# A change to a kernel

A Trainium2 kernel in Tile. Each change is traced through the code before it is run; then its result is given, and at the end why.

## The inputs

From the reference program:

~~~python
D_MODEL = 1024
BATCH = 1
SEQ = 256
DEPTH = 1
CHUNK = 64
Q_BLOCK = 2 * CHUNK
HEAD_DIM = 64
CONV_CH = 256
CONV_W = 3
SB_HEADS = 6
FOX_HEADS = 6
SB_DIM = SB_HEADS * HEAD_DIM
FOX_DIM = FOX_HEADS * HEAD_DIM
D_MIX = CONV_CH + SB_DIM + FOX_DIM
D_IN = 3 * CONV_CH + 3 * SB_DIM + 3 * FOX_DIM + FOX_HEADS
N_MOD = 6
N_EXPERTS = 32
TOP_K = 4
D_EXPERT = D_MODEL
SWIGLU_ALPHA = 1.702
SWIGLU_LIMIT = 7.0
EPS = 1e-6
kernel_name = 'hybrid_conv_stickbreak_fox_moe_adaln'
_drawn_inputs = setup_inputs
def setup_inputs(seed: int = 0) -> dict:
    key = jax.random.key(seed)
    ks = jax.random.split(key, 24)
    nrm = jax.random.normal
    f32 = jnp.float32
    L, D, E = DEPTH, D_MODEL, N_EXPERTS
    return {
        'x': nrm(ks[0], (BATCH, SEQ, D), f32),
        'c': nrm(ks[1], (BATCH, D), f32),
        'norm1_g': 1.0 + 0.05 * nrm(ks[2], (L, D), f32),
        'w_ada': 0.5 * D ** -0.5 * nrm(ks[3], (L, D, N_MOD * D), f32),
        'b_ada': 0.02 * nrm(ks[4], (L, N_MOD * D), f32),
        'w_in': D ** -0.5 * nrm(ks[5], (L, D, D_IN), f32),
        'conv_w': CONV_W ** -0.5 * nrm(ks[6], (L, CONV_W, CONV_CH), f32),
        'sb_q_g': 1.0 + 0.05 * nrm(ks[7], (L, HEAD_DIM), f32),
        'sb_k_g': 1.0 + 0.05 * nrm(ks[8], (L, HEAD_DIM), f32),
        'fox_q_g': 1.0 + 0.05 * nrm(ks[9], (L, HEAD_DIM), f32),
        'fox_k_g': 1.0 + 0.05 * nrm(ks[10], (L, HEAD_DIM), f32),
        'fox_f_b': 2.0 + 0.5 * nrm(ks[11], (L, FOX_HEADS), f32),
        'out_norm_g': 1.0 + 0.05 * nrm(ks[12], (L, D_MIX), f32),
        'w_out': D_MIX ** -0.5 * nrm(ks[13], (L, D_MIX, D), f32),
        'norm2_g': 1.0 + 0.05 * nrm(ks[14], (L, D), f32),
        'router_w': D ** -0.5 * nrm(ks[15], (L, D, E), f32),
        'router_b': 0.01 * nrm(ks[16], (L, E), f32),
        'w_mlp1': D ** -0.5 * nrm(ks[17], (L, E, D, 2 * D_EXPERT), f32),
        'b_mlp1': 0.01 * nrm(ks[18], (L, E, 2 * D_EXPERT), f32),
        'w_mlp2': D_EXPERT ** -0.5 * nrm(ks[19], (L, E, D_EXPERT, D), f32),
        'b_mlp2': 0.01 * nrm(ks[20], (L, E, D), f32),
    }
def setup_inputs(seed=0):
    import zlib
    import numpy as np
    out = dict(_drawn_inputs(seed))
    spreads = {}
    factors = {'sb_q_g': 5.896,
     'sb_k_g': 6.644,
     'fox_q_g': 6.262,
     'fox_k_g': 5.046,
     'router_b': 3.484,
     'b_mlp1': 28.214,
     'b_mlp2': 34.867}
    for name, (base, spread) in spreads.items():
        noise = np.random.default_rng([zlib.crc32(name.encode()), seed]).standard_normal(out[name].shape)
        drawn = base * np.exp(spread * noise) if base else spread * noise
        out[name] = __import__('jax').numpy.asarray(drawn.astype(out[name].dtype))
    for name, factor in factors.items():
        out[name] = (out[name] * factor).astype(out[name].dtype)
    return out
~~~

## The kernel

This version passes the check below.

~~~python
import itertools
from contextlib import ExitStack, contextmanager, nullcontext
import concourse.bass as bass
import concourse.tile as tile
from concourse import mybir
from concourse.masks import make_identity
from concourse._compat import with_exitstack
F32 = mybir.dt.float32
F32R = mybir.dt.float32r
I32 = mybir.dt.int32
U32 = mybir.dt.uint32
AF = mybir.ActivationFunctionType
ALU = mybir.AluOpType
AX = mybir.AxisListType
PSUM = bass.MemoryType.PSUM
P = 128
D = 1024
KD = D // P
S = 256
NT = S // P
NE = 32
TOPK = 4
HD = 64
EPS = 1e-6
BIG = -1.0e30
BIGGEST = 3.4e38
CH = 2048
KINDS = {"l": 7, "h": 8, "x": 2, "c": 3}
RING = "lhhllccchlhhhxhhlllx"
CAP = 64
MORE = ((64, 32), (96, 64), (160, 64), (224, 32))
C_C, C_N1, C_N2, C_ON, C_CW, C_G = 0, 8, 16, 24, 32, 38
C_FB, C_RB, C_BC = 42, 48, 80
NP1 = 128
def bcast(ap, n):
    return ap.rearrange("p (a o) -> p a o", o=1).to_broadcast([ap.shape[0], ap.shape[1], n])
@with_exitstack
def trunk(ctx: ExitStack, tc: tile.TileContext, x_d, p1_d, p2_d, be_d, ada_d, win_d, wout_d, w1_d, w2_d, out_d):
    nc = tc.nc
    const = ctx.enter_context(tc.tile_pool(name="const", bufs=1))
    ring = ctx.enter_context(tc.tile_pool(name="ring", bufs=2))
    tmp = ctx.enter_context(tc.tile_pool(name="tmp", bufs=2))
    sm = ctx.enter_context(tc.tile_pool(name="sm", bufs=2))
    psA = ctx.enter_context(tc.tile_pool(name="psA", bufs=2, space=PSUM))
    psB = ctx.enter_context(tc.tile_pool(name="psB", bufs=2, space=PSUM))
    def big(kind, name):
        return ring.tile([P, CH], F32, tag=kind, bufs=KINDS[kind], name=name)
    def t2k(name, dtype=F32):
        return tmp.tile([P, 512], dtype, tag="t2", name=name)
    def t4o(name):
        return tmp.tile([P, 1024], F32, tag="o", bufs=1, name=name)
    def t1k(name, tag="aT"):
        return sm.tile([P, 256], F32, tag=tag, name=name)
    def pa(name):
        return psA.tile([P, 2, 512], F32, tag="A", name=name)
    def pj(name):
        return psB.tile([P, 512], F32, tag="J", name=name)
    def pb(name):
        return psB.tile([P, 512], F32, tag="B", name=name)
    last = []
    def mm(out, lhsT, rhs, start, stop):
        last[:] = [nc.tensor.matmul(out, lhsT, rhs, start=start, stop=stop, skip_group_check=True).ins]
    def turn(out, in_):
        last[:] = [nc.tensor.transpose(out, in_, ident).ins]
    def queue(*stages):
        for stage in stages:
            with tc.issue_after(last[0]) if last else nullcontext():
                stage()
    def mm3(out, lhsT, rhs, start, stop):
        for i, j in ((0, 0), (0, 1), (1, 0)):
            mm(out, lhsT[i].bitcast(F32R), rhs[j].bitcast(F32R), start and i + j == 0, stop and i == 1)
    def load(src, name, p=P, kind="l"):
        t = big(kind, name)[0:p, 0:src.shape[1]]
        nc.sync.dma_start(t, src)
        return t
    def split(t, name):
        hi, lo = big("h", f"{name}h"), big("h", f"{name}l")
        for i in range(2):
            cs = slice(i * CH // 2, (i + 1) * CH // 2)
            nc.scalar.copy(hi[:, cs].bitcast(F32R), t[:, cs])
            nc.vector.tensor_tensor(lo[:, cs].bitcast(F32R), t[:, cs], hi[:, cs], op=ALU.subtract)
        return hi, lo
    def view(pair, pattern, **kw):
        return tuple(t.rearrange(pattern, **kw) for t in pair)
    nc.scalar.preload_act_table_set("natural_log_exp_and_others")
    p1 = sm.tile([P, NP1], F32, tag="ox", name="p1")
    nc.scalar.dma_start(p1, p1_d)
    xr = const.tile([P, NT, D], F32, name="xr")
    nc.sync.dma_start(xr, x_d.rearrange("(t p) d -> p t d", p=P))
    fw, rw = t1k("fw"), t1k("rw")
    ident = const.tile([P, P], F32, name="ident")
    make_identity(nc, ident)
    one = const.tile([P, 1], F32, name="one")
    nc.vector.memset(one, 1.0)
    masks = big("c", "masks").rearrange("p (n c) -> p n c", c=P)
    nones, LT, NGE, zero, BD = (masks[:, i, :] for i in range(5))
    ONGT = masks[:, 5:7, :]
    NSB = masks[:, 7:10, :]
    NFX = masks[:, 10:13, :]
    ones = ONGT[:, 0, :]
    nc.vector.memset(ones, 1.0)
    nc.vector.memset(nones, -1.0)
    nc.vector.memset(zero, 0.0)
    def keep(out, src, fill, sign, op):
        nc.gpsimd.affine_select(out=out, in_=src, compare_op=op, fill=fill, base=0,
                                pattern=[[-sign, P]], channel_multiplier=sign)
    LE = sm.tile([P, P], F32, tag="ox", name="LE")
    keep(LE, ones, 0.0, -1, ALU.is_ge)
    keep(LT, ones, 0.0, -1, ALU.is_gt)
    keep(NGE, nones, 0.0, 1, ALU.is_ge)
    keep(ONGT[:, 1, :], ones, 0.0, 1, ALU.is_gt)
    GT = ONGT[:, 1, :]
    for t, sign, op in ((NSB, -1, ALU.is_gt), (NFX, 1, ALU.is_ge)):
        nc.vector.memset(t[:, 1, :], 0.0)
        for b in (0, 2):
            keep(t[:, b, :], zero, BIG, sign, op)
    nc.vector.memset(BD, 0.0)
    nc.vector.memset(BD[0:64, 0:64], 1.0)
    nc.vector.memset(BD[64:128, 64:128], 1.0)
    SELE = const.tile([P, NE], F32, name="SELE")
    for j in range(4):
        r = slice(32 * j, 32 * j + 32)
        nc.vector.tensor_copy(SELE[r, :], ident[r, r])
    SEL6 = SELE[:, 0:6]
    slots = const.tile([P, CAP + 32], F32, name="slots")
    iote = const.tile([P, NE], F32, name="iote")
    for t, base in ((slots, 1), (iote, 0)):
        n = t.shape[1]
        ints = t2k(f"iota{base}", I32)[:, 0:n]
        nc.gpsimd.iota(ints, pattern=[[1, n]], base=base, channel_multiplier=0)
        nc.vector.tensor_copy(t, ints)
    quarter = const.tile([P, 4], F32, name="quarter")
    nc.vector.memset(quarter, 0.0)
    for j in range(4):
        nc.vector.memset(quarter[32 * j:32 * j + 32, j:j + 1], 1.0)
    epsc = const.tile([P, 1], F32, name="epsc")
    nc.vector.memset(epsc, EPS)
    def rsqrt_mean(out, in_, n):
        nc.scalar.activation(out, in_, AF.Ln, scale=1.0 / n, bias=epsc)
        nc.scalar.activation(out, out, AF.Exp, scale=-0.5)
    hT2 = tuple(big("c", f"hT{i}").rearrange("p (k s) -> p k s", k=KD) for i in "hl")
    xn = big("x", "xn").rearrange("p (t d) -> p t d", t=NT)
    hT = big("x", "hT").rearrange("p (k s) -> p k s", k=KD)
    qkSB = big("x", "qkSB")
    v = big("x", "v").rearrange("p (t n) -> p t n", t=NT)
    ada, win, wout = {}, {}, {}
    order = "a0 a4 w0 a1 w6 a5 a2 a6 a3 a7 p0 w1 p1 w2 w3 w7 a8 a12 w4 a16 a9 w8 w5 a17 a10 a13 a11 w9 a14 a18 w10 a20 a15 w11 a19 a22 a23 a21 o1 o2 o3"
    for name in order.split():
        kind, c = name[0], int(name[1:])
        if kind == "p":
            nc.sync.dma_start((fw, rw)[c], p2_d[c])
        else:
            tiles, src = {"a": (ada, ada_d), "w": (win, win_d), "o": (wout, wout_d)}[kind]
            tiles[c] = load(src[c], name)
    b2 = const.tile([P, 256], F32, name="b2")
    nc.sync.dma_start(b2, be_d[:, 1024:1280])
    b1 = const.tile([P, 1024], F32, name="b1")
    b1_in = load(be_d[:, 0:1024], "b1in")
    SEL2 = const.tile([P, 64], F32, name="SEL2")
    for r in (slice(0, 64), slice(64, 128)):
        nc.vector.tensor_copy(SEL2[r, :].bitcast(F32R), ident[r, r])
    sel2 = SEL2.rearrange("p (q e) -> p q e", q=2)
    def split_biases():
        low = slice(64, 128)
        nc.scalar.copy(b1.bitcast(F32R), b1_in)
        nc.vector.tensor_tensor(b1[low, :].bitcast(F32R), b1_in[low, :], b1[low, :], op=ALU.subtract)
    silu = const.tile([P, KD], F32, name="silu")
    nc.scalar.activation(silu, p1[:, C_C:C_C + KD], AF.Exp, scale=-1.0)
    nc.vector.tensor_scalar(silu, silu, 1.0, None, op0=ALU.add)
    nc.vector.reciprocal(silu, silu)
    nc.vector.tensor_mul(silu, silu, p1[:, C_C:C_C + KD])
    silu_row = t4o("silurow")
    ps = pa("silurow").rearrange("p b n -> p (b n)")
    for k in range(KD):
        mm(ps[:, k * P:(k + 1) * P], silu[:, k:k + 1].to_broadcast([P, P]), ident, True, True)
    nc.scalar.copy(silu_row[:, 0:512], ps[:, 0:512])
    nc.vector.tensor_copy(silu_row[:, 512:D], ps[:, 512:D])
    mods = const.tile([P, 6, KD], F32, name="mods")
    bada = p1[:, C_BC:C_BC + 48].rearrange("p (m k) -> p m k", m=6)
    def mod(m, c):
        w = ada[4 * m + c].rearrange("p (i k) -> p i k", i=2)
        for i in range(2):
            k = 2 * c + i
            nc.vector.scalar_tensor_tensor(w[:, i], w[:, i], 1.0, silu_row, op0=ALU.mult, op1=ALU.mult,
                                           accum_out=mods[:, m, k:k + 1])
    def biased(m, n, c):
        cs = slice(2 * c, 2 * c + 2)
        nc.vector.tensor_tensor(mods[:, m:m + n, cs], mods[:, m:m + n, cs], bada[:, m:m + n, cs], op=ALU.add)
    def shift_scale(m, c, gain):
        biased(m, 2, c)
        cs = slice(2 * c, 2 * c + 2)
        nc.vector.scalar_tensor_tensor(mods[:, m + 1, cs], mods[:, m + 1, cs], 1.0, p1[:, gain + 2 * c:gain + 2 * c + 2],
                                       op0=ALU.add, op1=ALU.mult)
    def on_rows(ps, m, c):
        for i in range(2):
            mm(ps[:, i * P:(i + 1) * P], mods[:, m, 2 * c + i:2 * c + i + 1].to_broadcast([P, P]), ident, True, True)
    xn2 = const.tile([P, NT, D], F32, name="xn2")
    scratch = itertools.cycle((xn2[:, 0, :], xn2[:, 1, :]))
    for t in range(NT):
        ss = sm.tile([P, 1], F32, tag="ss", name=f"n1ss{t}")
        nc.scalar.activation(xn2[:, t, :], xr[:, t, :], AF.Square, accum_out=ss)
        rsqrt_mean(ss, ss, D)
        nc.vector.tensor_scalar(xn[:, t, :], xr[:, t, :], ss, None, op0=ALU.mult)
    t1, s1 = mods[:, 0, :], mods[:, 1, :]
    turned1 = {}
    def turn1(c):
        turned1[c] = pb(f"hTps{c}").rearrange("p (k s) -> p k s", k=2)
        for i in range(2):
            for t in range(NT):
                k = 2 * c + i
                turn(turned1[c][:, i, t * P:(t + 1) * P], xn[:, t, k * P:(k + 1) * P])
    def ada1(c):
        for m in range(2):
            mod(m, c)
        shift_scale(0, c, C_N1)
    def modulated1(c):
        for i in range(2):
            k = 2 * c + i
            tr = turned1[c][:, i, :]
            nc.vector.tensor_scalar(hT[:, k, :], tr, s1[:, k:k + 1], t1[:, k:k + 1], op0=ALU.mult, op1=ALU.add)
            nc.scalar.copy(hT2[0][:, k, :].bitcast(F32R), hT[:, k, :])
            nc.vector.tensor_tensor(hT2[1][:, k, :].bitcast(F32R), hT[:, k, :], hT2[0][:, k, :], op=ALU.subtract)
    gains = const.tile([P, 4], F32, name="gains")
    nc.vector.tensor_copy(gains, p1[:, C_G:C_G + 4])
    for j in (0, 2):
        nc.vector.tensor_scalar(gains[:, j:j + 1], p1[:, C_G + j:C_G + j + 1], HD ** -0.5, None, op0=ALU.mult)
    class Proj:
        def __init__(self, c, ps=None):
            self.c, self.ps = c, pj(f"pr{c}") if ps is None else ps
            self.w = view(split(win[c], f"win{c}"), "p (k n) -> p k n", k=KD)
            self.k = 0
        def steps(self, n=KD):
            a, b = (hT2, self.w) if 6 <= self.c <= 8 else (self.w, hT2)
            for k in range(self.k, self.k + n):
                for j in range(2):
                    mm3(self.ps[:, j * S:(j + 1) * S], [x[:, k, j * P:(j + 1) * P] for x in a], [x[:, k, :] for x in b],
                        k == 0 and j == 0, k == KD - 1)
            self.k += n
            return self.ps
    def proj(c):
        return Proj(c).steps()
    def v_cols(ps, c):
        at = (c - 6) * S
        nc.scalar.copy(v[:, :, at:at + S], ps.rearrange("p (t n) -> p t n", t=NT))
    def qk_norm(ps, i):
        sq = t2k(f"qksq{i}")
        nc.scalar.activation(sq, ps, AF.Square)
        ps2 = pb(f"qkss{i}")
        mm(ps2, BD, sq, True, True)
        rsqrt_mean(sq, ps2, HD)
        mixer, pair = i // 3, i % 3
        for j in range(2):
            nc.vector.scalar_tensor_tensor(qk[mixer][:, 2 * pair + j, :], ps[:, j * S:(j + 1) * S],
                                           gains[:, 2 * mixer + j:2 * mixer + j + 1],
                                           sq[:, j * S:(j + 1) * S], op0=ALU.mult, op1=ALU.mult)
    def two(t):
        return t[:, 0:768].rearrange("p (h s) -> p h s", h=2), t[:, 1024:1792].rearrange("p (h s) -> p h s", h=2)
    def sb_scores(pair):
        q, k = qk[0][:, 2 * pair, :], qk[0][:, 2 * pair + 1, :]
        ps = pa(f"sb{pair}")
        for blk in range(2):
            for j in range(2):
                r = slice(64 * j, 64 * j + 64)
                if blk == 0:
                    mm(ps[:, j, 0:256], k[r, 0:P], q[r, :], True, False)
                else:
                    mm(ps[:, j, 256:384], k[r, P:S], q[r, P:S], False, True)
        z = ps[:, :, 0:384]
        e, r = two(big("h", f"sbt{pair}"))
        nc.scalar.activation(e, z, AF.Abs)
        nc.scalar.activation(e, e, AF.Exp, scale=-1.0)
        nc.scalar.activation(e, e, AF.Ln, bias=1.0)
        nc.vector.scalar_tensor_tensor(r, z, 0.0, e, op0=ALU.max, op1=ALU.add)
        for b in (0, 2):
            blk_ = r[:, :, b * P:(b + 1) * P]
            nc.vector.tensor_mul(blk_, blk_, LT.rearrange("p (o s) -> p o s", o=1).to_broadcast([P, 2, P]))
        return ps, e, r
    def sb_weights(ps, e, r):
        for j in range(2):
            mm(ps[:, j, 0:384], NGE, r[:, j, :], False, False)
            mm(ps[:, j, P:S], nones, r[:, j, 256:384], False, True)
        for j in range(2):
            nc.vector.tensor_tensor(e[:, j, :], ps[:, j, 0:384], NSB.rearrange("p b s -> p (b s)"), op=ALU.add)
        nc.scalar.activation(e, e, AF.Exp)
        return e
    def values(w, chunk):
        ps = pb(f"pv{chunk}")
        head = 2 * (chunk - 2)
        for t in range(NT):
            for j in range(2):
                o = ps[64 * j:64 * j + 64, 0:256] if t == 0 else ps[64 * j:64 * j + 64, P:S]
                rhs = w[:, j, 0:256] if t == 0 else w[:, j, 256:384]
                mm(o, v[:, t, (head + j) * HD:(head + j + 1) * HD], rhs, t == 0, t == 1)
        sq = next(scratch)
        nc.scalar.copy(sq[:, 512:512 + S], ps[:, 0:S])
        nc.scalar.activation(sq[:, 0:S], sq[:, 512:512 + S], AF.Square)
        return sq
    def head_norm(sq, chunk):
        ps = pb(f"hnps{chunk}")
        mm(ps[:, 0:S], BD, sq[:, 0:S], True, True)
        rsqrt_mean(sq[:, 256:256 + S], ps[:, 0:S], HD)
        nc.vector.scalar_tensor_tensor(yT[:, chunk, :], sq[:, 512:512 + S], p1[:, C_ON + chunk:C_ON + chunk + 1],
                                       sq[:, 256:256 + S], op0=ALU.mult, op1=ALU.mult)
    logf = const.tile([P, NT, 6], F32, name="logf")
    def forget_gate():
        ps = pb("flog")
        for h in range(2):
            for j in range(4):
                k = 2 * j + h
                mm(ps[32 * j:32 * j + 32, :S], fw[:, 32 * k:32 * k + 32], hT[:, k, :], h == 0, h == 1)
        part = sm.tile([P, 256], F32, tag="part", name="flogp")
        nc.scalar.copy(part, ps[:, :S])
        ps = pb("flogt")
        for t in range(NT):
            mm(ps[:, 8 * t:8 * t + 6], part[:, t * P:(t + 1) * P], SEL6, True, True)
        f = sm.tile([P, NT, 6], F32, tag="f", name="f")
        g = sm.tile([P, NT, 6], F32, tag="f", name="g")
        nc.vector.tensor_tensor(f, ps[:, 0:16].rearrange("p (t n) -> p t n", t=NT)[:, :, 0:6],
                                p1[:, C_FB:C_FB + 6].rearrange("p (o n) -> p o n", o=1).to_broadcast([P, NT, 6]),
                                op=ALU.add)
        nc.scalar.activation(g, f, AF.Abs)
        nc.scalar.activation(g, g, AF.Exp, scale=-1.0)
        nc.scalar.activation(g, g, AF.Ln, bias=1.0)
        nc.vector.scalar_tensor_tensor(logf, f, 0.0, g, op0=ALU.min, op1=ALU.subtract)
    def fox_scores(pair):
        q, k = qk[1][:, 2 * pair, :], qk[1][:, 2 * pair + 1, :]
        tt = big("h", f"fxt{pair}")
        fa = tt[:, 0:512].rearrange("p (j t s) -> p j t s", j=2, t=2)
        w = tt[:, 1024:1792].rearrange("p (h s) -> p h s", h=2)
        for j in range(2):
            for t in range(NT):
                nc.scalar.activation(fa[:, j, t, :], LE, AF.Copy, scale=logf[:, t, 2 * pair + j:2 * pair + j + 1])
        ps = pa(f"fx{pair}")
        for blk in range(2):
            for j in range(2):
                r = slice(64 * j, 64 * j + 64)
                if blk == 0:
                    mm(ps[:, j, 0:P], q[r, 0:P], k[r, 0:P], True, False)
                else:
                    mm(ps[:, j, P:384], q[r, P:S], k[r, :], False, False)
        for j in range(2):
            h = 2 * pair + j
            mm(ps[:, j, 0:P], fa[:, j, 0, :], GT, False, False)
            mm(ps[:, j, P:S], logf[:, 0, h:h + 1].to_broadcast([P, P]), GT, False, False)
            mm(ps[:, j, P:384], fa[:, j, 1, :], ONGT.rearrange("p b s -> p (b s)"), False, True)
        st = sm.tile([P, 2, 3, 2], F32, tag="st", name=f"st{pair}")
        for j in range(2):
            nc.vector.tensor_tensor(w[:, j, :], ps[:, j, 0:384], NFX.rearrange("p b s -> p (b s)"), op=ALU.add)
            for b, cols in ((0, slice(0, P)), (1, slice(P, 384))):
                nc.vector.tensor_reduce(st[:, j, 0, b:b + 1], w[:, j, cols], axis=AX.X, op=ALU.max)
            nc.vector.tensor_scalar(st[:, j, 0, :], st[:, j, 0, :], -1.0, None, op0=ALU.mult)
            for b, cols in ((0, slice(0, P)), (1, slice(P, 384))):
                nc.scalar.activation(w[:, j, cols], w[:, j, cols], AF.Exp, bias=st[:, j, 0, b:b + 1],
                                     accum_out=st[:, j, 1, b:b + 1])
            nc.vector.reciprocal(st[:, j, 2, :], st[:, j, 1, :])
            for b, cols in ((0, slice(0, P)), (1, slice(P, 384))):
                nc.scalar.activation(w[:, j, cols], w[:, j, cols], AF.Copy, scale=st[:, j, 2, b:b + 1])
        return tt, w
    def fox_weights(tt, w, pair):
        ps = pa(f"fxT{pair}")
        wT = tt[:, 0:768].rearrange("p (h s) -> p h s", h=2)
        for j in range(2):
            for b in range(3):
                turn(ps[:, j, b * P:(b + 1) * P], w[:, j, b * P:(b + 1) * P])
        nc.scalar.copy(wT, ps[:, :, 0:384])
        return wT
    def conv_taps(ps, b):
        tt = next(scratch)
        nc.scalar.copy(tt[:, 0:S], ps[:, 0:S])
        vp = tt[:, 256:256 + S + 2]
        nc.vector.memset(vp[:, 0:2], 0.0)
        nc.vector.tensor_mul(vp[:, 2:], tt[:, 0:S], ps[:, S:2 * S])
        cw = p1[:, C_CW + 3 * b:C_CW + 3 * b + 3]
        y = sm.tile([P, S], F32, tag="part", name=f"cy{b}")
        nc.vector.tensor_scalar(y, vp[:, 0:S], cw[:, 0:1], None, op0=ALU.mult)
        nc.vector.scalar_tensor_tensor(y, vp[:, 1:S + 1], cw[:, 1:2], y, op0=ALU.mult, op1=ALU.add)
        nc.vector.scalar_tensor_tensor(y, vp[:, 2:S + 2], cw[:, 2:3], y, op0=ALU.mult, op1=ALU.add)
        return y
    def conv_out(ps, y, b):
        sq = next(scratch)
        nc.vector.tensor_mul(sq[:, 512:512 + S], y, ps[:, b * S:(b + 1) * S])
        nc.scalar.activation(sq[:, 0:S], sq[:, 512:512 + S], AF.Square)
        return sq
    g1 = sm.tile([P, D], F32, tag="xg", bufs=1, name="g1")
    g2 = const.tile([P, 512], F32, name="g2")
    t2, s2 = mods[:, 3, :], mods[:, 4, :]
    def gate_row(m, c):
        ps = pb(f"row{m}{c}")[:, 0:256]
        on_rows(ps, m, c)
        if m == 2:
            nc.scalar.copy(g1[:, 256 * c:256 * c + 256], ps)
        else:
            r = slice(0, 64) if c < 2 else slice(64, 128)
            nc.scalar.copy(g2[r, 256 * (c % 2):256 * (c % 2) + 256], ps[r, :])
            r = slice(32 * c, 32 * c + 32)
            nc.gpsimd.tensor_tensor(b2[r, :], b2[r, :], g2[r, 256 * (c % 2):256 * (c % 2) + 256], op=ALU.mult)
    def gate_cols(m, c):
        mod(m, c)
        biased(m, 1, c)
    ops = {}
    def out_proj(t, ks, first=False, last=False, ns=(0, 1)):
        if t not in ops:
            ops[t] = pa(f"op{t}")
        ps = ops[t]
        for i, k in enumerate(ks):
            for n in ns:
                mm(ps[:, n, :], yT[:, k, t * P:(t + 1) * P], wout[k // 2][:, k % 2 * D + n * 512:k % 2 * D + (n + 1) * 512],
                   first and i == 0, last and i == len(ks) - 1)
    two_ps = pa("pr17")
    early = {}
    def begin(c, ps=None):
        early[c] = Proj(c, ps)
    def steps(c, n=KD):
        early[c].steps(n - early[c].k)
    queue(lambda: turn1(0),
          lambda: ada1(0),
          lambda: begin(0),
          lambda: turn1(1),
          lambda: modulated1(0),
          lambda: ada1(1),
          lambda: modulated1(1),
          lambda: begin(6),
          lambda: steps(0, 4),
          lambda: turn1(2),
          lambda: ada1(2),
          lambda: turn1(3),
          lambda: steps(6, 4),
          lambda: modulated1(2),
          lambda: ada1(3),
          lambda: steps(0, 6),
          lambda: modulated1(3),
          lambda: steps(6, 6),
          lambda: begin(1, two_ps[:, 0, :]),
          lambda: steps(1, 6),
          lambda: steps(0),
          lambda: steps(6),
          lambda: steps(1),
          lambda: begin(7, two_ps[:, 1, :]),
          lambda: steps(7))
    qk = [t.rearrange("p (i s) -> p i s", s=S) for t in (qkSB, big("h", "qkFX"))]
    yT = big("h", "yT").rearrange("p (k s) -> p k s", k=KD)
    for t in (qk[1], yT):
        nc.vector.tensor_copy(t[:, 0, 0:1], one)
    forget_gate()
    qk_norm(early[0].ps, 0)
    v_cols(early[6].ps, 6)
    qk_norm(early[1].ps, 1)
    v_cols(early[7].ps, 7)
    wout[0] = load(wout_d[0], "o0", kind="x")
    a2 = proj(2)
    s0 = sb_scores(0)
    gate_cols(2, 0)
    mod(3, 0)
    a3 = proj(3)
    s1_ = sb_scores(1)
    qk_norm(a2, 2)
    gate_row(2, 0)
    gate_cols(2, 1)
    w0 = sb_weights(*s0)
    mod(4, 0)
    a4 = proj(4)
    qk_norm(a3, 3)
    d0 = values(w0, 2)
    gate_row(2, 1)
    gate_cols(2, 2)
    shift_scale(3, 0, C_N2)
    w1 = sb_weights(*s1_)
    s2_ = sb_scores(2)
    mod(3, 1)
    a5 = proj(5)
    head_norm(d0, 2)
    qk_norm(a4, 4)
    d1 = values(w1, 3)
    f0 = fox_scores(0)
    gate_row(2, 2)
    gate_cols(2, 3)
    w2 = sb_weights(*s2_)
    mod(4, 1)
    split_biases()
    a8 = proj(8)
    head_norm(d1, 3)
    qk_norm(a5, 5)
    v_cols(a8, 8)
    d2 = values(w2, 4)
    gate_row(2, 3)
    shift_scale(3, 1, C_N2)
    f1 = fox_scores(1)
    x0 = fox_weights(*f0, 0)
    mod(3, 2)
    a9 = proj(9)
    head_norm(d2, 4)
    d3 = values(x0, 5)
    y0 = conv_taps(a9, 0)
    f2 = fox_scores(2)
    x1 = fox_weights(*f1, 1)
    mod(4, 2)
    gate_cols(5, 0)
    a10 = proj(10)
    head_norm(d3, 5)
    d4 = values(x1, 6)
    y1 = conv_taps(a10, 1)
    shift_scale(3, 2, C_N2)
    gate_cols(5, 1)
    x2 = fox_weights(*f2, 2)
    mod(3, 3)
    a11 = proj(11)
    head_norm(d4, 6)
    d5 = values(x2, 7)
    gate_cols(5, 2)
    d6 = conv_out(a11, y0, 0)
    mod(4, 3)
    out_proj(0, (2, 3), first=True)
    head_norm(d5, 7)
    head_norm(d6, 0)
    gate_cols(5, 3)
    d7 = conv_out(a11, y1, 1)
    out_proj(0, (4, 5))
    head_norm(d7, 1)
    shift_scale(3, 3, C_N2)
    out_proj(0, (6, 7, 0, 1), last=True)
    weight = const.tile([P, NT, NE], F32, name="gate")
    ss2 = const.tile([P, NT, 2], F32, name="ss2")
    def residual(t, n):
        cs = slice(512 * n, 512 * n + 512)
        y = t2k(f"n2j{t}{n}")
        nc.vector.tensor_mul(y, ops[t][:, n, :], g1[:, cs])
        nc.vector.tensor_add(xr[:, t, cs], xr[:, t, cs], y)
        nc.scalar.activation(y, xr[:, t, cs], AF.Square, accum_out=ss2[:, t, n:n + 1])
    rstd2 = const.tile([P, NT], F32, name="rstd2")
    def norm2(t):
        r = rstd2[:, t:t + 1]
        nc.vector.tensor_add(r, ss2[:, t, 0:1], ss2[:, t, 1:2])
        rsqrt_mean(r, r, D)
        nc.scalar.activation(xn2[:, t, 0:512], xr[:, t, 0:512], AF.Copy, scale=r)
        nc.vector.tensor_scalar(xn2[:, t, 512:D], xr[:, t, 512:D], r, None, op0=ALU.mult)
    h2T = {}
    def turned2(t, bs=range(2)):
        if t not in h2T:
            h2T[t] = (sm.tile([P, D], F32, tag="xg", bufs=1, name="h2T") if t else t4o("h2T0")).rearrange("p (k s) -> p k s", k=KD)
        for b in bs:
            ps = pb(f"h2ps{t}{b}")
            for i in range(4):
                k = 4 * b + i
                turn(ps[:, i * P:(i + 1) * P], xr[:, t, k * P:(k + 1) * P])
            o = h2T[t][:, 4 * b:4 * b + 4, :]
            ps = ps.rearrange("p (k s) -> p k s", k=4)
            if b:
                nc.vector.tensor_copy(o, ps)
            else:
                nc.scalar.copy(o, ps)
    logits = {}
    lg, mask, ex, top, rs = [], [], [], [], []
    def router_tiles():
        all_ = t4o("router")
        at = 0
        for out, n in ((lg, NE), (mask, NE), (ex, NE), (top, 8), (rs, 3)):
            for t in range(NT):
                out.append(all_[:, at:at + n])
                at += n
    def logit(t):
        ps = pb(f"lg{t}")
        for h in range(2):
            for j in range(4):
                k = 4 * h + j
                mm(ps[32 * j:32 * j + 32, 0:P], rw[:, NE * k:NE * (k + 1)], h2T[t][:, k, :], h == 0, h == 1)
        part = sm.tile([P, 256], F32, tag="part", name=f"lgp{t}")
        nc.scalar.copy(part[:, 0:P], ps[:, 0:P])
        logits[t] = part
    def route(t):
        ps = pb(f"lgt{t}")
        mm(ps[:, 0:NE], logits[t][:, 0:P], SELE, True, True)
        nc.vector.scalar_tensor_tensor(lg[t], ps[:, 0:NE], rstd2[:, t:t + 1], rc, op0=ALU.mult, op1=ALU.add)
        nc.vector.max(top[t], lg[t])
        nc.vector.tensor_scalar(rs[t][:, 0:1], top[t][:, 0:1], -1.0, None, op0=ALU.mult)
        nc.vector.memset(top[t][:, TOPK:8], -BIGGEST)
        nc.vector.match_replace(mask[t], top[t], lg[t], BIGGEST)
        nc.vector.tensor_tensor(mask[t], mask[t], lg[t], op=ALU.not_equal)
    def gates(t):
        nc.scalar.activation(ex[t], lg[t], AF.Exp, bias=rs[t][:, 0:1])
        nc.vector.scalar_tensor_tensor(weight[:, t, :], ex[t], 1.0, mask[t], op0=ALU.mult, op1=ALU.mult,
                                       accum_out=rs[t][:, 1:2])
        nc.vector.reciprocal(rs[t][:, 2:3], rs[t][:, 1:2])
        nc.vector.tensor_scalar(weight[:, t, :], weight[:, t, :], rs[t][:, 2:3], None, op0=ALU.mult)
    rc = const.tile([P, NE], F32, name="rc")
    rwk = rw.rearrange("p (k n) -> p k n", k=KD)
    part = t1k("rcp", "part")
    nc.vector.tensor_tensor(part.rearrange("p (k n) -> p k n", k=KD), rwk, bcast(t2, NE), op=ALU.mult)
    nc.vector.tensor_reduce(rc, part.rearrange("p (k n) -> p n k", k=KD), axis=AX.X, op=ALU.add)
    ps = pb("rc")
    mm(ps[:, 0:NE], one.to_broadcast([P, P]), rc, True, True)
    nc.vector.tensor_tensor(rc, ps[:, 0:NE], p1[:, C_RB:C_RB + NE], op=ALU.add)
    nc.vector.tensor_tensor(rwk, rwk, bcast(s2, NE), op=ALU.mult)
    for n in range(2):
        residual(0, n)
    pos = const.tile([P, NT, NE], F32, name="pos")
    def place(t):
        ps = pb(f"pos{t}")[:, 0:NE]
        if t:
            mm(ps, one.to_broadcast([P, P]), mask[0], True, False)
        mm(ps, LE, mask[t], t == 0, True)
        nc.vector.tensor_tensor(pos[:, t, :], ps, mask[t], op=ALU.mult)
    def onehot(oh, base, m, es, pos):
        at = slots[:, base:base + m].rearrange("p (o c) -> p o c", o=1).to_broadcast([P, len(es), m])
        nc.vector.tensor_tensor(oh, at, bcast(pos[:, es[0]:es[0] + len(es)], m), op=ALU.is_equal)
    def gather(ps, oh, t, w, ks=range(KD)):
        for k in ks:
            mm(ps[k * w // 512][:, k * w % 512:k * w % 512 + w], xn2[:, t, k * P:(k + 1) * P], oh.rearrange("p e c -> p (e c)"),
               t == 0 and k * w % 512 == 0, t == NT - 1)
    def modulated2(xg, ps, w):
        for k in (0, 4, 1, 5, 2, 6, 3, 7):
            o = xg[:, k].rearrange("p e c -> p (e c)")
            x = ps[k * w // 512][:, k * w % 512:k * w % 512 + w]
            if k > 3:
                nc.vector.tensor_scalar(o, x, s2[:, k:k + 1], t2[:, k:k + 1],
                                        op0=ALU.mult, op1=ALU.add)
            else:
                nc.scalar.activation(o, x, AF.Identity, scale=s2[:, k:k + 1], bias=t2[:, k:k + 1])
    def slots_first(sc, og, name):
        ps = pb(f"og{name}")
        for t in range(NT):
            turn(ps[:, t * P:(t + 1) * P], og[:, t].rearrange("p e c -> p (e c)"))
        nc.scalar.copy(sc, ps[:, 0:S])
    ready, rows = {}, {}
    class Prepare:
        def __init__(self, e):
            self.e = e
            self.oh = sm.tile([P, NT, 2, CAP], F32, tag="part", name=f"oh{e}")
            if e:
                ps = pa(f"xg{e}")
                self.ps = [ps[:, b, :] for b in range(2)]
            else:
                self.ps = [pj(f"xg0_{b}") for b in range(2)]
        def half(self, t, ks=range(KD)):
            if 0 in ks:
                onehot(self.oh[:, t], 0, CAP, [self.e, self.e + 1], pos[:, t])
            gather(self.ps, self.oh[:, t], t, 2 * CAP, ks)
        def rest(self):
            e = self.e
            xg = sm.tile([P, KD, 2, CAP], F32, tag="xg", bufs=1, name=f"xg{e}")
            modulated2(xg, self.ps, 2 * CAP)
            og = sm.tile([P, NT, 2, CAP], F32, tag="part", name=f"og{e}")
            ox = sm.tile([P, NT, 2, 32], F32, tag="ox", name=f"ox{e}")
            sc = sm.tile([P, S], F32, tag="sc", name=f"sc{e}")
            for t in range(NT):
                if e == 0:
                    gates(t)
                onehot(ox[:, t], CAP, 32, [e, e + 1], pos[:, t])
                nc.vector.tensor_tensor(og[:, t], self.oh[:, t], bcast(weight[:, t, e:e + 2], CAP), op=ALU.mult)
            slots_first(sc, og, e)
            pick = sm.tile([P, 2, P], F32, tag="pick", name=f"pick{e}")
            for i in range(2):
                nc.gpsimd.tensor_copy(pick[:, i].rearrange("p (q m) -> p q m", q=2).bitcast(F32R),
                                      sel2[:, :, e + i:e + i + 1].to_broadcast([P, 2, CAP]))
            rows[e // 2] = pick
            for i in range(2):
                ready[e + i] = xg[:, :, i, :], sc, ox[:, :, i, :]
    def prepare(e):
        p = Prepare(e)
        for t in range(NT):
            p.half(t)
        p.rest()
    def hint(e):
        tc.mark_branch_hint_location(f"few{e}", "LikelyTaken", [mybir.EngineType.PE])
    out_proj(1, range(KD), True, True, (0,))
    turned2(0)
    norm2(0)
    residual(1, 0)
    out_proj(1, range(0, 4), True, False, (1,))
    logit(0)
    router_tiles()
    route(0)
    out_proj(1, range(4, KD), False, True, (1,))
    with tc.issue_after(last[0]):
        hint(0)
    residual(1, 1)
    p0 = Prepare(0)
    cnt = const.tile([1, NE], I32, name="cnt")
    def counts():
        ps = pb("cnt")
        for t in range(NT):
            mm(ps[0:1, 0:NE], one, mask[t], t == 0, t == NT - 1)
        nc.vector.tensor_copy(cnt, ps[0:1, 0:NE])
    queue(lambda: place(0),
          lambda: gate_row(5, 0),
          lambda: turned2(1, [0]),
          lambda: gate_row(5, 1),
          lambda: turned2(1, [1]),
          lambda: norm2(1),
          lambda: p0.half(0, range(0, 4)),
          lambda: logit(1),
          lambda: p0.half(0, range(4, 6)),
          lambda: route(1),
          lambda: p0.half(0, range(6, 8)),
          lambda: place(1),
          counts,
          lambda: p0.half(1))
    p0.rest()
    w1s, w2s = {}, {}
    todo = [(e, i) for e in range(NE) for i in range(12)]
    def prefetch(n):
        for _ in range(min(n, len(todo))):
            e, i = todo.pop(0)
            t = big(RING[(12 * e + i) % len(RING)], f"we{e}_{i}")
            src = w1_d[e, i] if i < 8 else w2_d[e, i - 8]
            n = 1 if todo else 2
            for c in range(n):
                cs = slice(c * CH // n, (c + 1) * CH // n)
                nc.sync.dma_start(t[:, cs], src[:, cs])
            (w1s if i < 8 else w2s).setdefault(e, []).append(t)
    prefetch(len(RING))
    def biases(u, e, G, m):
        n = 512 * m // P
        c = P // m // 2
        b = b1[:, 512 * G:512 * G + 512]
        if c == 1:
            mm(u, rows[e // 2][:, e % 2].bitcast(F32R), b.bitcast(F32R), True, False)
        else:
            b = b.rearrange("p (s c n) -> p c s n", s=2, c=c)
            for q in range(2 * c):
                mm(u[m * q:m * q + m, 0:2 * n].rearrange("p (s n) -> p s n", s=2),
                   sel2[:, q // c, e:e + 1].to_broadcast([P, m]), b[:, q % c], True, False)
    def first(u, e, G, xg, m, name, a=None):
        n = 512 * m // P
        c = P // m // 2
        out = [u[m * q:m * q + m, 0:2 * n].rearrange("p (s n) -> p s n", s=2) for q in range(P // m)]
        biases(u, e, G, m)
        for k in range(KD):
            w = w1s[e][4 * G + k // 2][:, k % 2 * D:(k % 2 + 1) * D].rearrange("p (h s c n) -> p h c s n", h=2, s=2, c=c)
            for q, o in enumerate(out):
                mm(o, xg[:, k], w[:, q // c, q % c], False, k == KD - 1)
        t = t2k(f"sw{name}")
        gl, sg = t[:, 0:n], t[:, n:2 * n]
        if a is None:
            a = t1k(f"a{name}", "partp")
        ln = a[:, 0:n]
        nc.vector.tensor_scalar(gl, u[:, 0:n], 7.0, None, op0=ALU.min)
        nc.scalar.activation(sg, gl, AF.Sigmoid, scale=1.702)
        nc.vector.tensor_scalar(ln, u[:, n:2 * n], 7.0, -7.0, op0=ALU.min, op1=ALU.max)
        nc.vector.scalar_tensor_tensor(ln, ln, 1.0, gl, op0=ALU.add, op1=ALU.mult)
        nc.vector.tensor_mul(ln, ln, sg)
        return ln
    def turned(ln, m, aT, name):
        n = 512 * m // P
        ps = pb(f"aT{name}")
        for j in range(n // P):
            turn(ps[:, j * P:(j + 1) * P], ln[:, j * P:(j + 1) * P])
        nc.scalar.copy(aT.rearrange("p j s -> p (j s)"), ps[:, 0:n])
    def second(ps, e, G, aT, m, between=None):
        n = D * m // P
        jobs = []
        k = 4 * G
        for q in range(P // m):
            for j in range(n // 2 // P):
                jobs.append((aT[:, j, m * q:m * q + m], w2s[e][k // 2][:, k % 2 * D:(k % 2 + 1) * D]))
                k += 1
        def products(i):
            lhsT, w = jobs[i]
            for q in range(P // m):
                mm(ps[m * q:m * q + m, 0:n], lhsT, w[:, q * n:(q + 1) * n], G == 0 and i == 0, G == 1 and i == len(jobs) - 1)
        half = len(jobs) // 2
        for i in range(half):
            products(i)
        if between:
            queue(between)
        with tc.issue_after(last[0]) if between else nullcontext():
            for i in range(half, len(jobs)):
                products(i)
    def second_biases(ys):
        for j in range(4):
            g = t1k(f"gate{j}", "part")
            nc.vector.tensor_scalar(g, gateT, quarter[:, j:j + 1], None, op0=ALU.mult)
            for t in range(NT):
                mm(ys[t][:, j // 2, j % 2 * 256:j % 2 * 256 + 256], g[:, t * P:(t + 1) * P], b2, j % 2 == 0, False)
    def scatter(o, sc, name, bias=False):
        ys = [pa(f"y{name}_{t}") for t in range(NT)]
        if bias:
            second_biases(ys)
        for t, y in enumerate(ys):
            for h in range(2):
                mm(y[:, h, :], sc[:, t * P:(t + 1) * P], o[:, h * 512:h * 512 + 512], not bias, True)
            nc.vector.tensor_add(xr[:, t, :], xr[:, t, :], y.rearrange("p h m -> p (h m)"))
    def gather32(xg, oh, name):
        ps = pb(f"xg{name}")[:, 0:256]
        for t in range(NT):
            x = xn2[:, t, :].rearrange("p (k q i) -> p q k i", k=KD, q=4)
            for q in range(4):
                mm(ps[32 * q:32 * q + 32, :].rearrange("p (k i) -> p k i", k=KD), oh[:, t], x[:, q], t == 0, t == 1)
        nc.vector.transpose(xg.rearrange("p k c -> p (k c)"), ps)
        nc.vector.tensor_tensor(xg, xg, bcast(s2, 32), op=ALU.mult)
        nc.vector.tensor_tensor(xg, xg, bcast(t2, 32), op=ALU.add)
    def more(e, a, aT, base, m):
        name = f"{e}_{base}"
        n, c = D * m // P, P // m
        xg = t2k(f"xg{name}")[:, 0:KD * m].rearrange("p (k c) -> p k c", k=KD)
        og, sc = (t1k(f"{x}{name}", "part") for x in ("og", "sc"))
        og = og.rearrange("p (t e c) -> p t e c", t=NT, e=c)
        if base == CAP:
            oh = ready[e][2]
        else:
            oh = a[:, 0:NT * m].rearrange("p (t e c) -> p t e c", t=NT, e=1)
            past = sm.tile([P, NT, 1], F32, tag="past", bufs=1, name=f"past{name}")
            nc.vector.tensor_scalar(past, pos[:, :, e:e + 1], float(base), None, op0=ALU.subtract)
            for t in range(NT):
                onehot(oh[:, t], 0, m, [0], past[:, t])
            oh = oh[:, :, 0, :]
        if m == 32:
            gather32(xg, oh, name)
        else:
            ps = pa(f"xg{name}")
            ps = [ps[:, b, :] for b in range(2)]
            for t in range(NT):
                gather(ps, oh[:, t].rearrange("p (e c) -> p e c", e=1), t, m)
            modulated2(xg.rearrange("p k (e c) -> p k e c", e=1), ps, m)
        for t in range(NT):
            nc.vector.tensor_scalar(og[:, t], oh[:, t:t + 1, :].to_broadcast([P, c, m]), weight[:, t, e:e + 1], None, op0=ALU.mult)
        slots_first(sc, og, name)
        us = pa(f"u{name}")
        ps = pa(f"o{name}")[:, 0, :]
        half = [slice(n // 2 * G % 256, n // 2 * G % 256 + n // 2) for G in range(2)]
        def inner_columns(G):
            first(us[:, G, :], e, G, xg, m, f"{name}_{G}", a[:, half[G]])
        def result(G):
            x = aT[:, half[G]].rearrange("p (j s) -> p j s", s=P)
            turned(a[:, half[G]], m, x, f"{name}_{G}")
            second(ps, e, G, x, m)
        inner_columns(0)
        if m == 32:
            inner_columns(1)
            result(0)
        else:
            result(0)
            inner_columns(1)
        result(1)
        o = t2k(f"o{name}")[:, 0:n]
        if c == 2:
            nc.vector.tensor_mul(o, ps[:, 0:n], g2)
        else:
            for q in range(c):
                r = slice(m * q, m * q + m)
                nc.vector.tensor_mul(o[r, :], ps[r, 0:n], g2[r, q % 2 * n:q % 2 * n + n])
        for t in range(NT):
            for i in range(c // 2):
                y = pa(f"y{name}_{t}{i}")
                for h in range(2):
                    r = slice(m * (2 * i + h), m * (2 * i + h) + m)
                    mm(y[:, h, 0:n], sc[r, t * P:(t + 1) * P], o[r, :], True, True)
                x = xr[:, t, 2 * i * n:2 * (i + 1) * n].rearrange("p (h n) -> p h n", h=2)
                nc.vector.tensor_add(x, x, y[:, :, 0:n])
    def if_more(n_e, e, a, aT, blocks=MORE):
        with tc.If(n_e > blocks[0][0], label=f"few{e}") if blocks is MORE else tc.If(n_e > blocks[0][0]):
            more(e, a, aT, *blocks[0])
            if blocks[1:]:
                if_more(n_e, e, a, aT, blocks[1:])
    @contextmanager
    def behind_branch():
        traced = nc.cur_bb.bb.instructions
        n, branch = len(traced), traced[-1].name
        yield
        for i in traced[n:]:
            if i.engine == mybir.EngineType.PE:
                tc.add_manual_dep(i, branch, mybir.DependencyInfo(mybir.DependencyClass.NoSync, mybir.DependencyReason.DATA))
    gateT = const.tile([P, S], F32, name="gateT")
    def turned_gates():
        ps = pb("gateT")[:, 0:S]
        for t in range(NT):
            rep = sm.tile([P, 4, NE], F32, tag="part", name=f"gate4_{t}")
            nc.vector.tensor_copy(rep, weight[:, t, :].rearrange("p (o n) -> p o n", o=1).to_broadcast([P, 4, NE]))
            turn(ps[:, t * P:(t + 1) * P], rep.rearrange("p j n -> p (j n)"))
        nc.scalar.copy(gateT, ps)
    def tokens(e):
        traced = nc.cur_bb.bb.instructions
        n = len(traced)
        value = nc.values_load(cnt[0:1, e:e + 1], min_val=0, max_val=S)
        return value, next(i for i in traced[n:] if i.engine == mybir.EngineType.PE)
    late = None
    n_next, _ = tokens(0)
    for e in range(NE):
        if e:
            prefetch(4)
        xg, sc, _ = ready[e]
        aT = [t1k(f"aT{e}_{G}").rearrange("p (j s) -> p j s", j=2) for G in range(2)]
        n_e = n_next
        if_more(n_e, e, t1k(f"am{e}", "partp"), t1k(f"aTm{e}"))
        with behind_branch():
            if e + 1 < NE:
                hint(e + 1)
            a = first(pj(f"u{e}_0"), e, 0, xg, CAP, f"{e}_0")
        if late:
            scatter(*late, e == 2)
        turned(a, CAP, aT[0], f"{e}_0")
        a = first(pj(f"u{e}_1"), e, 1, xg, CAP, f"{e}_1")
        if e + 1 < NE:
            n_next, read = tokens(e + 1)
        if e == 0:
            gate_row(5, 2)
            gate_row(5, 3)
            turned_gates()
        if e % 2 and e + 1 < NE:
            prepare(e + 1)
        ps = pj(f"o{e}")
        with tc.issue_after(read):
            second(ps, e, 0, aT[0], CAP, lambda: turned(a, CAP, aT[1], f"{e}_1"))
        prefetch(8)
        second(ps, e, 1, aT[1], CAP)
        if e % 2 == 0:
            o = t4o(f"o{e}")
        for h in range(2):
            r = slice(64 * h, 64 * h + 64)
            nc.vector.tensor_mul(o[64 * (e % 2):64 * (e % 2) + 64, 512 * h:512 * h + 512], ps[r, :], g2[r, :])
        late = (o, sc, str(e)) if e % 2 else None
        del w1s[e], w2s[e]
    o, sc, _ = late
    ys = [pa(f"y{t}") for t in range(NT)]
    for h in range(2):
        cs = slice(512 * h, 512 * h + 512)
        for t in range(NT):
            mm(ys[t][:, h, :], sc[:, t * P:(t + 1) * P], o[:, cs], True, True)
            nc.vector.tensor_add(xr[:, t, cs], xr[:, t, cs], ys[t][:, h, :])
            (nc.sync, nc.scalar)[t].dma_start(out_d[t * P:(t + 1) * P, cs], xr[:, t, cs])
def _layout(inp):
    import numpy as np
    f = {k: np.asarray(v) for k, v in inp.items()}
    def cols(v, n=P):
        return v.reshape(-1, n).T
    def rows(v, n):
        return np.broadcast_to(v.reshape(1, -1), (P, n))
    w_in = f["w_in"][0]
    twice = lambda v: np.concatenate([v, v]).reshape(P, 1)
    fw = np.concatenate([w_in[:, 3072:], np.zeros((D, 26), np.float32)], axis=1)
    fw = fw.reshape(KD, P, 32).transpose(1, 0, 2).reshape(P, KD * 32)
    p1 = np.concatenate([
        cols(f["c"][0]), cols(f["norm1_g"][0]), cols(f["norm2_g"][0]), cols(f["out_norm_g"][0]),
        f["conv_w"][0].reshape(3, 2, P).transpose(2, 1, 0).reshape(P, 6),
        twice(f["sb_q_g"][0]), twice(f["sb_k_g"][0]), twice(f["fox_q_g"][0]), twice(f["fox_k_g"][0]),
        rows(f["fox_f_b"][0], 6), rows(f["router_b"][0], NE),
        cols(f["b_ada"][0]),
    ], axis=1)
    b1 = f["b_mlp1"][0].reshape(NE, 2, 2, 256, 2).transpose(2, 0, 1, 4, 3).reshape(2 * NE, 1024)
    be = np.concatenate([np.concatenate([b1, b1]), f["b_mlp2"][0].reshape(NE, 4, 256).transpose(1, 0, 2).reshape(4 * NE, 256)], axis=1)
    rw = f["router_w"][0].reshape(KD, P, NE).transpose(1, 0, 2).reshape(P, KD * NE)
    w1 = f["w_mlp1"][0].reshape(NE, KD // 2, 2, P, 2, 2, 256, 2)
    w1 = w1.transpose(0, 4, 1, 3, 2, 5, 7, 6).reshape(NE, 8, P, CH)
    pick = []
    for m in range(2):
        q0 = 768 + m * 1152
        for pr in range(3):
            pick += [(q0 + 128 * pr, 128), (q0 + 384 + 128 * pr, 128)]
    pick += [(768 + 768, 384), (1920 + 768, 384)]
    pick += [(256, 128), (512, 128), (384, 128), (640, 128), (0, 256)]
    win = np.concatenate([w_in[:, a:a + n] for a, n in pick], axis=1)
    def blocks(w, n):
        return w.reshape(KD, P, -1, n).transpose(2, 1, 0, 3).reshape(-1, P, KD * n)
    return {
        "x": f["x"][0], "p1": p1, "p2": np.stack([fw, rw]), "be": be,
        "ada": f["w_ada"][0].reshape(D, 24, 2, P).transpose(1, 3, 2, 0).reshape(24, P, CH), "win": blocks(win, 256),
        "wout": f["w_out"][0].reshape(4, 2, P, D).transpose(0, 2, 1, 3).reshape(4, P, CH),
        "w1": w1,
        "w2": f["w_mlp2"][0].reshape(NE, 4, 2, P, D).transpose(0, 1, 3, 2, 4).reshape(NE, 4, P, CH),
    }
def kernel(**inputs):
    import numpy as np
    import concourse.bacc as bacc
    from concourse.bass_utils import run_bass_kernel_spmd
    arrays = {f"in_{k}": np.ascontiguousarray(v) for k, v in _layout(inputs).items()}
    nc = bacc.Bacc("TRN2", target_bir_lowering=False, num_devices=1, dynamic_dma_scratch_size=1024)
    args = [nc.dram_tensor(k, v.shape, mybir.dt.from_np(v.dtype), kind="ExternalInput").ap() for k, v in arrays.items()]
    args.append(nc.dram_tensor("out", (S, D), F32, kind="ExternalOutput").ap())
    with tile.TileContext(nc) as tc:
        trunk(tc, *args)
    r = run_bass_kernel_spmd(nc, [arrays], core_ids=[0])
    return r.results[0]["out"].reshape(1, S, D)
~~~

## The check

Each version is built for the chip and then run in the instruction-level simulator with its race detector on. The run must end, and the outputs must be finite and agree with the reference within bounds. A version can fail by a data race, a semaphore race, a deadlock, NaN or inf, wrong values, a read of memory that it has not written, or a refusal by the build. The simulator fills memory that was never written with NaN and refuses most reads of bytes that still belong to an earlier tile. Tile gives a tile its slot at its first write; tiles of one tag take their slots in the order in which the code first writes them, while other ready work may be reordered; a deadlock over slots is found when the kernel is built.

## Change 1, to the kernel above

~~~diff
--- before.py
+++ after.py
@@ -620,7 +620,7 @@
         for t in range(NT):
             turn(ps[:, t * P:(t + 1) * P], og[:, t].rearrange("p e c -> p (e c)"))
         nc.scalar.copy(sc, ps[:, 0:S])
-    ready, rows = {}, {}
+    ready, rows, last_sc = {}, {}, []
     class Prepare:
         def __init__(self, e):
             self.e = e
@@ -647,6 +647,13 @@
                 onehot(ox[:, t], CAP, 32, [e, e + 1], pos[:, t])
                 nc.vector.tensor_tensor(og[:, t], self.oh[:, t], bcast(weight[:, t, e:e + 2], CAP), op=ALU.mult)
             slots_first(sc, og, e)
+            if e == NE - 2:
+                og = sm.tile([P, NT, 2, CAP], F32, tag="pick", name="oglast")
+                for t in range(NT):
+                    nc.vector.tensor_scalar(og[:, t], self.oh[:, t, 1:2, :].to_broadcast([P, 2, CAP]),
+                                            weight[:, t, e + 1:e + 2], None, op0=ALU.mult)
+                last_sc.append(sm.tile([P, S], F32, tag="sclast", bufs=1, name="sclast"))
+                slots_first(last_sc[0], og, "last")
             pick = sm.tile([P, 2, P], F32, tag="pick", name=f"pick{e}")
             for i in range(2):
                 nc.gpsimd.tensor_copy(pick[:, i].rearrange("p (q m) -> p q m", q=2).bitcast(F32R),
@@ -771,13 +778,13 @@
             nc.vector.tensor_scalar(g, gateT, quarter[:, j:j + 1], None, op0=ALU.mult)
             for t in range(NT):
                 mm(ys[t][:, j // 2, j % 2 * 256:j % 2 * 256 + 256], g[:, t * P:(t + 1) * P], b2, j % 2 == 0, False)
-    def scatter(o, sc, name, bias=False):
+    def scatter(o, sc, name, bias=False, p=P):
         ys = [pa(f"y{name}_{t}") for t in range(NT)]
         if bias:
             second_biases(ys)
         for t, y in enumerate(ys):
             for h in range(2):
-                mm(y[:, h, :], sc[:, t * P:(t + 1) * P], o[:, h * 512:h * 512 + 512], not bias, True)
+                mm(y[:, h, :], sc[0:p, t * P:(t + 1) * P], o[0:p, h * 512:h * 512 + 512], not bias, True)
             nc.vector.tensor_add(xr[:, t, :], xr[:, t, :], y.rearrange("p h m -> p (h m)"))
     def gather32(xg, oh, name):
         ps = pb(f"xg{name}")[:, 0:256]
@@ -886,7 +893,7 @@
                 hint(e + 1)
             a = first(pj(f"u{e}_0"), e, 0, xg, CAP, f"{e}_0")
         if late:
-            scatter(*late, e == 2)
+            scatter(*late, e == 2, CAP if e == NE - 1 else P)
         turned(a, CAP, aT[0], f"{e}_0")
         a = first(pj(f"u{e}_1"), e, 1, xg, CAP, f"{e}_1")
         if e + 1 < NE:
@@ -897,26 +904,41 @@
             turned_gates()
         if e % 2 and e + 1 < NE:
             prepare(e + 1)
+        if e == NE - 1:
+            y0, y1 = pa("y0"), pa("y1")
+            ys = {(0, 0): y0[:, 0, :], (0, 1): y1[:, 0, :], (1, 1): y0[:, 1, :]}
+            for t, h in ys:
+                mm(ys[t, h], ident, xr[:, t, 512 * h:512 * h + 512], True, False)
         ps = pj(f"o{e}")
         with tc.issue_after(read):
             second(ps, e, 0, aT[0], CAP, lambda: turned(a, CAP, aT[1], f"{e}_1"))
         prefetch(8)
         second(ps, e, 1, aT[1], CAP)
+        if e == NE - 1:
+            break
         if e % 2 == 0:
             o = t4o(f"o{e}")
         for h in range(2):
             r = slice(64 * h, 64 * h + 64)
             nc.vector.tensor_mul(o[64 * (e % 2):64 * (e % 2) + 64, 512 * h:512 * h + 512], ps[r, :], g2[r, :])
-        late = (o, sc, str(e)) if e % 2 else None
+        late = (o, sc, str(e)) if e % 2 or e == NE - 2 else None
         del w1s[e], w2s[e]
-    o, sc, _ = late
-    ys = [pa(f"y{t}") for t in range(NT)]
-    for h in range(2):
+    o = t2k("olast")
+    nc.vector.tensor_mul(o, ps, g2)
+    ys[1, 0] = pb("y10")
+    for t, h in ys:
+        r = slice(64 * h, 64 * h + 64)
+        mm(ys[t, h], last_sc[0][r, t * P:(t + 1) * P], o[r, :], (t, h) == (1, 0), True)
+    for t, h in ys:
         cs = slice(512 * h, 512 * h + 512)
-        for t in range(NT):
-            mm(ys[t][:, h, :], sc[:, t * P:(t + 1) * P], o[:, cs], True, True)
-            nc.vector.tensor_add(xr[:, t, cs], xr[:, t, cs], ys[t][:, h, :])
-            (nc.sync, nc.scalar)[t].dma_start(out_d[t * P:(t + 1) * P, cs], xr[:, t, cs])
+        x = xr[:, t, cs]
+        if (t, h) == (1, 0):
+            nc.vector.tensor_add(x, x, ys[t, h])
+        elif t == h:
+            nc.scalar.copy(x, ys[t, h])
+        else:
+            nc.vector.tensor_copy(x, ys[t, h])
+        (nc.scalar if t == h else nc.sync).dma_start(out_d[t * P:(t + 1) * P, cs], x)
 def _layout(inp):
     import numpy as np
     f = {k: np.asarray(v) for k, v in inp.items()}
~~~

### Trace

**1. The diff, hunk by hunk.**
- Hunk 1: adds the list `last_sc`.
- Hunk 2: in `rest()` for e = 30, adds `oglast` ([P,2,2,64], tag "pick", 2 slots), `sclast` ([P,256], own tag, 1 slot) and one more `slots_first` (`pb("oglast")`, tag "B").
- Hunk 3: `scatter` gains `p`, the contraction rows of `sc` and `o`.
- Hunk 4: the scatter in trip e = 31 uses p = 64.
- Hunk 5: trip 31 takes `y0`, `y1` (tag "A", 2 slots of 2 banks) and seeds three banks with `xr` through `ident`. Trip 30 sets `late`. Trip 31 breaks. The tail adds `olast` (tag "t2"), `y10` (tag "B"), four matmuls, evacuations and stores.

**2. `oglast` values.** `prepare(30)` runs in trip 29. `self.oh[:, t, 1:2, :]` is the one-hot of expert 31, broadcast to [P,2,64] and scaled by `weight[:, t, 31:32]`. After `turn`, `sclast` row r is slot r % 64 of expert 31, so rows 0-63 and 64-127 are equal, and column t·128+i is the token. `oh` is written by `half(t)` for both t before `rest()`. Operands are SBUF on VectorE, all starting at partition 0.

**3. Slots of tag "pick".** Order of first writes: pick26, pick28, oglast, pick30. `oglast` needs pick26's slot, and its last reader is `biases` in trip 27, already traced. pick30 needs pick28's slot or `oglast`'s. Is pick28 still needed later in the code? `biases` reads `rows[14]` in `first(..., 29, 0)` and `first(..., 29, 1)`, both before `prepare(30)`. In `more`, m = 64 also reads `rows[e // 2]`, but `if_more` of trip 29 stands earlier still. No cycle forms. The tag grows from 1024 B ([P,2,128] fp32) to 2·2·64·4 = 1024 B, so not at all.

**4. Slots of tag "part".** oh30 and og30 hold both slots. oh30 now lives until the `oglast` writes, which need only a "pick" slot. No new "part" tile is written in between, so the longer life blocks nothing.

**5. SBUF space, bytes per partition.**
- ring: 20 × 8192 = 163840.
- tmp: t2 4096 + o 4096 = 8192.
- sm: aT 2048, ox 1024, ss 64, part 2048, f 128, st 128, xg 4096, sc 2048, pick 2048, partp 2048, past 32 = 15712.
- const: xr 8192, xn2 8192, b1 4096, g2 2048, b2 1024, gateT 1024, ident 512, slots 384, three of 256, five of 128 or less with mods 192, and small ones, about 27300.

The total is about 215000, plus 1024 for `sclast`, about 216100. The Trainium skill, SBUF — State Buffer, gives 224 KiB active less the descriptor scratch. The kernel passes `dynamic_dma_scratch_size=1024`, so about 228000 is available. The default 16 KiB reserve would leave about 212,800, below the old total, which confirms that the smaller scratch applies. About 12 KiB stays free.

**6. Trip 30 and the half scatter.** Trip 30 scatters pair (28,29) with p = 128, then allocates o30 (tag "o", one slot, freed by that scatter). It writes `o[0:64, 512h:...]` for h = 0, 1 and sets `late = (o30, sc30, "30")`. Trip 31 reads `o[0:64]` and `sc[0:64]`. Rows 64-127 of o30 are never written, and p = 64 keeps the matmul off them. `sc30` rows 0-63 are expert 30, from `og[:, t]` with e = 0 first. `bias` is `e == 2`, false here, so each matmul starts its own bank. Tile names y30_0 and y30_1 are new.

**7. Seeds.** `mm(ys[t,h], ident, xr[:, t, cs], True, False)` gives `ident.T @ xr = xr`, fp32, N = 512, one bank each. Banks: (0,0) is y0 bank 0, (1,1) is y0 bank 1, (0,1) is y1 bank 0. Each is started once. Does `xr` change afterwards? Its writers in trip 31 are `if_more(31)` and the scatter of 30, both traced before the seeds, so Tile's read-after-write edges order them. The next writers are the final evacuations, which follow the seed reads. The seed holds everything but expert 31's first 64 slots.

**8. Slots of tag "A".** y30_0 and y30_1 are released by their `tensor_add`, then y0 and y1 take both slots to the end. Is another `pa` needed? `prepare` is skipped at e = 31, `second` uses `pj`, `turned` uses `pb`, and the tail uses `pb("y10")`. None follows. On TensorE the seeds come after the scatter matmuls they depend on.

**9. `issue_after(read)` and the break.** `read` is from trip 30, as before. `prefetch(8)` finds `todo` empty. The break skips only `del` and the old multiply. "J" holds u31_1 and o31, unchanged. "t2": `olast` takes the slot of sw31_0, long read.

**10. `olast`.** `second` with m = 64 writes `ps[64q:64q+64, 0:512]` for output columns q·512 onward, so all 128 partitions are written. `g2` rows 0-63 hold gate columns 0-511 and rows 64-127 columns 512-1023. The product has one PSUM input, and row 64h+s is slot s, half h.

**11. Final matmuls.** The dict order is (0,0), (0,1), (1,1), (1,0). lhsT `sclast[r, t·128:...]` and rhs `o[r, :]` share the start partition 64h, so K = 64. The Trainium skill, PSUM — Partial Sum Buffer, says a start clears the written-bits of its own bank only, and a matmul without start adds where they are set. The seeds set all 512 columns on 128 partitions, and no other start touches those three banks while y0 and y1 are live. (1,0) starts fresh in y10.

**12. Row tiles in one bank?** The same skill page warns that two row tiles must not write one bank together.
- (0,0): rows 0-63, y0 bank 0.
- (0,1): rows 64-127, y1 bank 0.
- (1,1): rows 64-127, y0 bank 1.
- (1,0): rows 0-63, y10.

These are four different banks. y0 is one tile written from two row tiles, but in separate banks. Each seed is a full 128-row matmul in another tiling mode, and the final matmul is issued only after `olast`, which depends on all of `second(31)`, itself behind the seeds on TensorE. In the half scatter both h use rows 0-63.

**13. Evacuation.** ScalarE copies y0 banks 0 and 1. VectorE copies y1 bank 0 and adds y10 to `xr[:, 1, 0:512]`, which was not seeded. No bank is read by two engines, and y1 bank 1 is never read. The four stores cover t ∈ {0,1} × h ∈ {0,1}, disjoint in `out_d`, each after its writer by Tile's dependency. The removed tail had only Tile-made waits.

**14. Weighing.** No certain fault appears in slots, space, unwritten reads or accumulation flags. The riskiest new access is the accumulation from rows 64-127 into y0 bank 1 beside rows 0-63 into bank 0. The line `ys = {(0, 0): y0[:, 0, :], (0, 1): y1[:, 0, :], (1, 1): y0[:, 1, :]}` closes it by keeping every group in its own bank. The version is expected to pass.

Verdict before the run: it passes the check (chance of passing: 84 in 100).

### Result

The version passed the check. It also gave the right result on a Trainium2 chip.

## Why change 1 passed

A near version deadlocked:

~~~text
DeadlockException: Deadlock detected!
Tile sclast_23447 (needed by I-23451, InstTensorCopy from kernel.py::622) is waiting for a slot of tag 'sc' of pool 'sm' (bufs=2); all of that tag's slots are held by sc28_21983, sc30_23435.
Tile xg30_64_23510 (needed by I-23506, BassTileConditionalBlock from kernel.py::857) is waiting for a slot of tag 'B' of pool 'psB' (bufs=2); only 1 of that tag's slots is held (by oglast_23448), but this control-flow block can't start until as many are free as its body uses.
[cut]
~~~

From that version to this one:

~~~diff
--- before.py
+++ after.py
@@ -649,9 +649,9 @@
             slots_first(sc, og, e)
             if e == NE - 2:
-                og = sm.tile([P, NT, 2, CAP], F32, tag="part", name="oglast")
+                og = sm.tile([P, NT, 2, CAP], F32, tag="pick", name="oglast")
                 for t in range(NT):
                     nc.vector.tensor_scalar(og[:, t], self.oh[:, t, 1:2, :].to_broadcast([P, 2, CAP]),
                                             weight[:, t, e + 1:e + 2], None, op0=ALU.mult)
-                last_sc.append(sm.tile([P, S], F32, tag="sc", name="sclast"))
+                last_sc.append(sm.tile([P, S], F32, tag="sclast", bufs=1, name="sclast"))
                 slots_first(last_sc[0], og, "last")
             pick = sm.tile([P, 2, P], F32, tag="pick", name=f"pick{e}")
~~~

The change could most easily have broken on the slot of `sclast`, which is first written in `prepare(30)`, during trip 29, and read only in the tail. Tag "sc" has two slots. At that point sc28 and sc30 hold both, and sc28 is read until `scatter(*late, ...)` in trip 30.

The rule comes from the check's description and the message: a tile takes its slot at its first write, and an `If` block starts only when as many slots are free as its body uses.

With `tag="sc"`, the `nc.scalar.copy(sc, ps[:, 0:S])` in `slots_first` (I-23451) waits for a slot held by sc28_21983 or sc30_23435. Until it runs, oglast_23448 keeps a "B" slot, so the block of `if_more` in trip 30 (I-23506) cannot start. The message is cut here; the cycle likely closes because the scatter that frees sc28 is traced after that block.

`tag="sclast", bufs=1` gives the tile its own slot, so the copy runs and frees "B". Both versions keep sc28 and sc30 in "sc": two tiles fit two slots. The printed message does not blame the move of `oglast` from "part" to "pick"; that edit alone is not run.

The trace in hindsight. No step tested the slot of `sclast`: steps 1 and 5 noted its own tag and bytes but never set it against sc28 and sc30 in "sc". Step 14 therefore ranked the PSUM banks as riskiest, while the near run broke on this slot. Steps 3, 8, 11 and 12 closed the other real risks: "pick" and "A" slots, start flags, row tiles. Step 12's "itself behind the seeds on TensorE" is not shown: `issue_after(read)` orders `second(31)` only behind `read`, and Tile may reorder other ready work. The three final matmuls into seeded banks follow their seeds all the same, since each accumulates into the bank its seed wrote and Tile tracks that write. Step 9's "only" leaves out the `late` assignment, which the break also skips and which nothing reads afterwards. The other steps hold. Step 5 inferred the limit of about 228000 bytes from `dynamic_dma_scratch_size=1024`; the build settles that the space fits. The chip run gave the right result with y0's two banks written from different row tiles.

To carry over. When a change adds a tile to a tag or gives it a long life, list the tiles that hold that tag's slots at its first write and find their last readers. If a last reader is traced after an `If` block that needs a slot the waiting write keeps occupied, the build can deadlock.
